# A change to a kernel

A Trainium2 kernel in raw Bass. Each change is traced through the code before it is run; then its result is given, and at the end why.

## The inputs

From the reference program:

~~~python
D_MODEL = 1024
BATCH = 1
SEQ = 256
DEPTH = 2
GRID_W = 64
CTX_LEN = 256
HEAD_DIM = 64
MIX_WIDTH = D_MODEL
N_MIX_HEADS = MIX_WIDTH // HEAD_DIM
N_DIR = 2
RET_HEADS = N_MIX_HEADS // 4
RET_WIDTH = RET_HEADS * HEAD_DIM
RET_CHUNK = 128
GDN_HEADS = N_MIX_HEADS // 4
GDN_WIDTH = GDN_HEADS * HEAD_DIM
GDN_CHUNK = 64
GDN_CONV = 5
SWA_HEADS = N_MIX_HEADS - RET_HEADS - GDN_HEADS
SWA_KV_HEADS = SWA_HEADS // 4
SWA_GROUP = SWA_HEADS // SWA_KV_HEADS
SWA_WIDTH = SWA_HEADS * HEAD_DIM
SWA_KV_WIDTH = SWA_KV_HEADS * HEAD_DIM
WINDOW = 128
ATTN_BLOCK = 128
ROPE_BASE = 10000.0
RET_COLS = 4 * RET_WIDTH
GDN_COLS = 4 * GDN_WIDTH + 2 * N_DIR * GDN_HEADS
SWA_COLS = SWA_WIDTH + 2 * SWA_KV_WIDTH
IN_COLS = RET_COLS + GDN_COLS + SWA_COLS
DENSE_FF = 2816
N_EXPERTS = 8
TOP_K = 2
EXPERT_FF = 3584
MOE_BLOCK = 128
N_DENSE_LAYERS = (DEPTH + 1) // 2
N_MOE_LAYERS = DEPTH // 2
EPS = 1e-6
kernel_name = 'hybrid_retention_deltanet_swa_moe_dit'
~~~

The reference program's inputs, by name, type and shape:

~~~text
x: float32 [1, 256, 1024]
c: float32 [1, 1024]
ctx: float32 [1, 256, 1024]
c_ctx: float32 [1024]
ada_w: float32 [2, 1024, 6144]
ada_b: float32 [2, 6144]
norm1_g: float32 [2, 1024]
w_in: float32 [2, 1024, 2832]
ret_decay: float32 [2, 2, 4]
ret_gn_g: float32 [2, 256]
gdn_conv_w: float32 [2, 5, 768]
gdn_a_log: float32 [2, 2, 4]
gdn_dt_bias: float32 [2, 2, 4]
gdn_norm_g: float32 [2, 64]
swa_sink: float32 [2, 8]
w_out: float32 [2, 1024, 1024]
norm2_g: float32 [2, 1024]
ffn_w1: float32 [1, 1024, 2816]
ffn_w3: float32 [1, 1024, 2816]
ffn_w2: float32 [1, 2816, 1024]
router_w: float32 [1, 1024, 8]
moe_w1: float32 [1, 8, 1024, 3584]
moe_w3: float32 [1, 8, 1024, 3584]
moe_w2: float32 [1, 8, 3584, 1024]
final_g: float32 [1024]
~~~

## The kernel

This version passes the check below. Parts that the changes do not touch are left out, as marked.

~~~python
from contextlib import ExitStack
import numpy as np
import concourse.bass as bass
from concourse import mybir
F32 = mybir.dt.float32
I32 = mybir.dt.int32
ALU = mybir.AluOpType
ACT = mybir.ActivationFunctionType
AX_X = mybir.AxisListType.X
P = 128
D = 1024
DT = D // P
CTX = 256
LAT = 256
TOK = CTX + LAT
# ... lines 16 to 19 left out
CHUNK = 64
# ... lines 21 to 24 left out
GROUP = 32
GROUPS = (3, 1, 4, 3, 3, 3, 3, 1)
BY_COUNT = (5, 0, 2, 3, 4, 1, 6)
SPILL = 5
# ... lines 29 to 34 stand in the diff
NEG = -1e30
SLOT = 4096
COND = 38
# ... lines 38 to 45 left out
CONST = {}
_at = 0
for _name, _n in (("ident", P), ("ones", P), ("eps", 1), ("expert", 8), ("token", 2), ("turn_at", 7), ("room", 8), ("fold", 8), ("centre", P), ("head2", 2), ("incl0", P), ("incl1", P), ("half0", 1),
                  ("half1", 1), ("neg0", CHUNK), ("neg1", CHUNK), ("eye", CHUNK), ("before", P), ("iota", P), ("same", P),
                  ("level", 6 * CHUNK), ("keep", 5 * CHUNK), ("tri", 2 * CHUNK), ("diff", 512), ("diag2", 512),
                  ("band", 512), ("cos", LAT), ("sin", LAT)):
    CONST[_name] = (_at, _n)
    _at += _n
NCONST = _at
# ... lines 55 to 59 left out
V_ADAB, V_N1, V_N2, V_CONV, V_RETG, V_FIN, V_GDNG, V_C, V_CC, NVEC = 0, 48, 56, 64, 94, 96, 104, 105, 113, 121
def const_table():
# ... lines 62 to 66 left out
    row, col = r[:, None], r[None, :]
    same = row // CHUNK == col // CHUNK
# ... lines 69 to 109 left out
class Ledger:
    def __init__(self, nc, ctx, known):
        self.nc, self.ctx, self.known = nc, ctx, known
        self.sems, self.count, self.at = {}, {}, {}
    def sem(self, name):
        if name not in self.sems:
            self.sems[name] = self.ctx.enter_context(self.nc.semaphore(name))
        return self.sems[name]
    def mark(self, name, key, n=1):
        self.count[name] = self.count.get(name, 0) + n
        assert (name, key) not in self.at, (name, key)
        self.at[name, key] = self.count[name]
        return self.sem(name), n
    def when(self, name, key):
        if self.known is None:
            return self.sem(name), 1
        return self.sem(name), self.known.at[name, key]
    def note(self, name, key, value):
        assert (name, key) not in self.at, (name, key)
        self.at[name, key] = value
    def noted(self, name, key, default):
        return self.at.get((name, key), default) if self.known is None else self.known.at[name, key]
def build(nc, A, out, ctab, known):
    ctx = ExitStack()
    with ctx:
        L = Ledger(nc, ctx, known)
        mark, when = L.mark, L.when
        def sb(name, n, dt=F32):
            return ctx.enter_context(nc.sbuf_tensor(name, [P, n], dt))
        ring = sb("ring", NSLOT * SLOT)
        xT = sb("xT", DT * TOK)[:, :].rearrange("p (k n) -> p k n", k=DT)
# ... lines 141 to 143 left out
        table = sb("table", NCONST)
        work = sb("work", 6192)
        gates = sb("gates", 2048)
# ... lines 147 to 151 left out
        one = sb("one", 1)
# ... lines 153 to 155 left out
        psum = [ctx.enter_context(nc.psum_tensor(f"bank{i}", [P, 512], F32)) for i in range(8)]
# ... lines 157 to 159 left out
        ident = const("ident")
# ... lines 161 to 170 left out
        carve.at = SLOT
# ... lines 172 to 180 left out
        carve.at = 0
# ... lines 182 to 290 left out
        def in_dst(i, m, n):
# ... lines 292 to 295 left out
            to = zgate if name == "gvz" else rgate if name == "rvg" else sq if name == "sq" else rqk
# ... lines 297 to 304 left out
        osb = work[:, 0:2048]
        yrow = work[:, 2048:3072]
        wpick = work[:, 3072:4096]
        spread = work[:, 4096:5120]
# ... lines 309 to 351 left out
        assert sm_at[0] <= 616, sm_at
# ... lines 353 to 361 left out
        less, cmp1, cmp2 = (rts(64).rearrange("p (e f) -> p e f", e=8) for _ in range(3))
        rank, over, nm1, wsum, place, intf = rts(8), rts(8), rts(2), rts(2), rts(24), rts(EXPERTS + SPILL)
        nm4, over2, at2, n_spill, n_spill2 = rts(SPILL), rts(8), rts(8), rts(1), rts(1)
# ... lines 365 to 371 stand in the diff
        decayed = tmpB[:, 256:512].rearrange("p (d i n) -> p d i n", d=2, i=2)
        vnew = tmpA[:, 0:256]
        BOTH = [(t, d) for t in range(TT) for d in range(2)]
        def step_decay(n):
            at = [2 * (4 * d + t) * 2 + 2 * c for d, (t, c) in enumerate(steps(d)[n] for d in range(2))]
            apart = at[1] - at[0]
            x = small[:, sdec_at + at[0]:sdec_at + at[0] + 2 * apart].rearrange("p (d x) -> p d x", d=2)
            return x[:, :, 0:2].unsqueeze(3).broadcast_to([P, 2, 2, HD])
        VEC = [vecT[:, l * P:(l + 1) * P] for l in range(2)]
        modv = [m[:, :].rearrange("p (m v) -> p m v", v=2) for m in mods]
# ... lines 382 to 395 left out
        for l in range(2):
# ... lines 397 to 416 left out
            if l == 0:
                s = 3
                for half, (f0, f1) in enumerate(FF_PARTS):
                    for f in range(f0, f1, 2):
                        v = kslot(s)
                        load(("up", f), s, [(v[:, :, 0:256], wtile(A["ffn_w1"][0], f * P, 256)),
                                            (v[:, :, 256:512], wtile(A["ffn_w3"][0], f * P, 256))])
                        s = 7 - s
                    n = f1 - f0
                    for p in range(DT // 2):
                        v = slot(s)[:, 0:n * 2 * P].rearrange("p (q n) -> p q n", q=n)
                        load(("down", half, p), s, [(v, A["ffn_w2"][0][f0 * P:f1 * P, p * 2 * P:(p + 1) * 2 * P].rearrange(
                            "(q p) n -> p q n", p=P))])
                        s = 7 - s
        phase_done = ctx.enter_context(nc.semaphore("phase_done"))
        AFTER_PHASE = {("up", 0): 2}
        SUMS_LEAVE = {("gqk", 1): "up_sums", ("gvz", 1): ("down_sums", 1), ("kvab", 1): ("down_sums", 0)}
        moe_used = ctx.enter_context(nc.semaphore("moe_used"))
        moe_piece_full = [ctx.enter_context(nc.semaphore(f"moe_piece_full{s}")) for s in range(PIECE_SEMS)]
# ... lines 436 to 447 stand in the diff
            order = []
            for c in chunks:
# ... lines 450 to 453 left out
        NPIECE = len(stream(WHOLE))
# ... lines 455 to 486 left out
        FIXED = len(fixed_order)
# ... lines 488 to 490 left out
        def is_static(u):
            return type(u) is int and u < STATIC
# ... lines 493 to 525 left out
        def multiplied_before(u):
            return per_item(u, lambda g, n: g * n, 4 * len(WHOLE))
# ... lines 528 to 531 left out
        def wait_up(eng, u, kind, i, g):
            G, cs = groups(u), chunks_of(u)
            if g == G - 1:
                eng.wait_ge(moe_used, done_at(u, kind, cs[i]))
            else:
                eng.wait_ge(moe_up_done, ups_before(u) + ((2 * i + (kind == "w3")) * (G - 1) + g + 1))
        def groups(u):
            return GROUPS[PLAN[u][0]] if is_static(u) else 4
# ... lines 540 to 542 left out
        def open_bank(pe, key, b):
            if uses[b]:
                pe.wait_ge(L.sem(f"bank_read{b}"), uses[b])
            uses[b] += 1
            L.note("bank", key, b)
            L.note("turn", key, uses[b])
            return psum[b]
# ... lines 550 to 556 left out
        def filled(key):
            return mark(f"bank_full{L.at['bank', key]}", key)
        def bank(key):
            return psum[L.noted("bank", key, 0)]
        def full(key):
            return when(f"bank_full{L.noted('bank', key, 0)}", key)
        def read(key):
            assert key not in was_read, key
            was_read.add(key)
            return L.sem(f"bank_read{L.noted('bank', key, 0)}"), 1
        def drained(key):
            return L.sem(f"bank_read{L.noted('bank', key, 0)}"), L.noted("turn", key, 1)
# ... lines 569 to 582 left out
        def _(sp):
# ... lines 584 to 588 left out
            for key, s, pieces in loads:
# ... lines 590 to 592 left out
                if s in held:
                    sp.wait_ge(*when(*L.noted("released", held[s], ("bank_full0", "-"))))
                if key in SUMS_LEAVE:
                    sp.wait_ge(*when(*L.noted("released", SUMS_LEAVE[key], ("bank_full0", "-"))))
                if key in AFTER_PHASE:
                    sp.wait_ge(phase_done, 4 * AFTER_PHASE[key])
                for i, (dst, src) in enumerate(pieces):
                    sp.dma_start(dst, src).then_inc(
# ... lines 601 to 603 left out
            def expert(u, e):
                first_item = type(u) is int and u == 0
# ... lines 606 to 610 left out
                for n, (kind, c, b) in order:
                    dst = memory(u, n)
                    if first_item and before_load(u, n) == 0:
                        if n == UNREAD[0]:
                            sp.wait_ge(*full(("u", 1, 3)))
                        elif n == 0:
                            for d in range(2):
                                sp.wait_ge(*full(("go", 1, d, steps(d)[7][0])))
                        s = fixed_place[n][1] % RING // SLOT
                        if s in held:
                            sp.wait_ge(*when(*L.noted("released", held[s], ("bank_full0", "-"))))
                    else:
                        if first_item and n == first_in_rows:
                            sp.wait_ge(rows_stored, 32)
                        sp.wait_ge(moe_used, before_load(u, n))
# ... lines 626 to 632 left out
                    sp.dma_start(dst, src).then_inc(piece_sem(u, n), 16)
# ... lines 634 to 636 left out
            assert sorted(2 * SLOT + base for base in (0, 8192, GDIR, GDIR + 8192)) == \
                sorted(fixed_place[n][1] % RING for n in UNREAD)
            first_in_rows = [place[0] for place in fixed_place].index(0)
            for u in range(STATIC):
                if u == 1:
                    sp.wait_ge(ints_ready, 1)
                i = column(u)
                expert(u, sp.value_load(ints[0:1, i:i + 1], min_val=0, max_val=EXPERTS - 1) if u else 0)
            n_over = sp.value_load(ints[0:1, 0:1], min_val=0, max_val=SPILL)
            with sp.Fori(0, SPILL) as o:
                with sp.If(o < n_over):
                    e = sp.value_load(ints[0:1, bass.ds(o + EXPERTS, 1)], min_val=0, max_val=EXPERTS - 1)
                    sp.wait_ge(moe_used, pieces_before(o + STATIC))
                    sp.dma_start(hrow, token_rows.rearrange("(t p) n -> p t n", p=P)).then_inc(rows_stored, 16)
# ... lines 651 to 659 stand in the diff
            ada_bank = [None]
            def product(key, banks=range(8)):
                banks = [b for b in banks if b != ada_bank[0]]
                rot[0] += 1
                return open_bank(pe, key, banks[rot[0] % len(banks)])
            def mm(o, w, x, start=True, stop=True):
                return nc.tensor.matmul(o, w, x, start=start, stop=stop)
            def turn(o, x, n=P):
                return nc.tensor.transpose(o, x, ident[0:n, 0:n])
            def turn_vectors(l):
                pe.wait_ge(*when(f"vec_in{l}", l))
                o = product(("vec", l))
                turn(o[:, 0:NVEC], vrows[0:NVEC, l * P:(l + 1) * P], NVEC).then_inc(*filled(("vec", l)))
# ... lines 673 to 1065 left out
            CHUNKS = (slice(0, CHUNK), slice(CHUNK, P))
            def delta(l):
# ... lines 1068 to 1115 left out
                eye = const("eye")
# ... lines 1117 to 1122 left out
                for p in range(2):
                    for crossed in (True, False):
                        for c, cs in enumerate(CHUNKS):
                            to = CHUNKS[1 - c] if crossed else cs
# ... lines 1127 to 1464 left out
            def phase_leave(last):
                pe.wait_ge(*full_here(last))
                pe.sem_inc(phase_done, 1)
# ... lines 1468 to 1470 left out
                return L.sem(f"bank_full{L.at['bank', key]}"), L.at[f"bank_full{L.at['bank', key]}", key]
# ... lines 1472 to 1542 left out
            def turn_fetched(u):
                n = GROUP * groups(u)
                pe.wait_ge(rows_fetched, 16 * u)
# ... lines 1546 to 1550 left out
            def index_sums():
                pe.wait_ge(index_picked, 2 * (EXPERTS - 1))
                for col in range(1, EXPERTS):
                    for t in range(2):
                        ins = mm(psum[7][:, col - 1:col], index_pick(col, t), const("token")[:, t:t + 1], t == 0, t == 1)
                ins.then_inc(index_summed, 1)
            def scatter(u):
                pe.wait_ge(moe_y_ready, u + 1)
                pe.wait_ge(moe_spread_ready, u + 1)
                G = groups(u)
                for g in range(G):
                    for half in range(2):
                        for j in range(4):
                            rows_of = slice(GROUP * j, GROUP * j + GROUP)
                            ins = mm(psum[4 + j][:, half * 256:(half + 1) * 256],
# ... lines 1566 to 1571 stand in the diff
                first_item = type(u) is int and u == 0
                order = {k: n for n, k in enumerate(stream(cs))}
                def piece(kind, c, b):
# ... lines 1575 to 1577 left out
                def up(kind, i, between={}):
                    c = cs[i]
                    n = STRIP[c]
                    for k in range(DT):
# ... lines 1582 to 1584 left out
                        for g in range(G):
                            if k == 0:
                                if kind == "w3" and G > 1:
                                    pe.wait_ge(moe_silu_ready, done0 + (i * G + g + 1))
                                elif i:
                                    pe.wait_ge(moe_hid_ready, done0 + ((i - 1) * G + g + 1))
# ... lines 1591 to 1598 left out
                        ins.then_inc(moe_used, 1)
                def down(i, between={}):
                    c = cs[i]
                    last = down_pieces(c) - 1
                    for b in range(last + 1):
                        if b in between:
                            between[b]()
                        if first_item and (i, b) == (0, 0):
                            pe.wait_ge(index_ready, 1)
                        w = piece("w2", c, b).rearrange("p (q n) -> p q n", q=2)
                        by_group = [(q, g) for g in range(G) for q in range(2)]
                        for q, g in by_group if b == 0 else sorted(by_group):
                            if (b, q) == (0, 0):
                                pe.wait_ge(moe_hidT_ready, done0 + (i * G + g + 1))
                            for s in range(4):
                                ins = mm(psum[6 + g // 2][GROUP * s:GROUP * (s + 1), g % 2 * 256:(g % 2 + 1) * 256],
                                         hid_turned(c, b, q, g),
                                         w[:, q, s * 256:(s + 1) * 256],
                                         (i, b, q) == (0, 0, 0) and g % 2 == 0,
# ... lines 1618 to 1624 stand in the diff
                        g, t = divmod(x, 2)
                        ins = turn(psum[4 + x // 4][:, x % 4 * P:(x % 4 + 1) * P],
                                   wpick[:, (t * 4 + g) * P:(t * 4 + g + 1) * P])
                    ins.then_inc(moe_spread, 1)
                def next_rows():
# ... lines 1630 to 1635 stand in the diff
                up("w3", 0)
                if first_item:
                    index_sums()
                if len(cs) == 2:
                    up("w1", 1)
                    up("w3", 1)
                    down(0, {6: turn_spread})
                    down(1, {0: next_rows})
# ... lines 1644 to 1672 stand in the diff
            def fn(o, i, f, **kw):
                return nc.scalar.activation(o, i, f, **kw)
            def preload_sqrt():
                step(fn(one[:, 0:1], eps, ACT.Sqrt))
            act.dma_start(table[:, 0:NEARLY], ctab[:, 0:NEARLY]).then_inc(*mark("early_in", 0, 16))
            def by_row(ap):
                return ap.rearrange("(r p) -> r p", p=P)
            def vectors(l):
                def vec(r, n, src, last=False):
                    act.dma_start(vrows[r:r + n, l * P:(l + 1) * P], src)\
                        .then_inc(*mark(f"vec_in{l}", l if last else (l, r), 16))
                vec(V_ADAB, 48, by_row(A["ada_b"][l]))
                vec(V_N1, 8, by_row(A["norm1_g"][l]))
                vec(V_N2, 8, by_row(A["norm2_g"][l]))
                vec(V_CONV, 30, A["gdn_conv_w"][l].rearrange("a (c p) -> (a c) p", p=P))
                vec(V_RETG, 2, by_row(A["ret_gn_g"][l]))
                vec(V_FIN, 8, by_row(A["final_g"]))
                for p in range(2):
                    act.dma_start(vrows[V_GDNG:V_GDNG + 1, l * P + p * HD:l * P + (p + 1) * HD],
                                  A["gdn_norm_g"][l:l + 1, :]).then_inc(*mark(f"vec_in{l}", (l, "g", p), 16))
# ... lines 1693 to 1695 left out
            for k in range(1, DT, 2):
                act.wait_ge(*full(("x", k)))
                fn(xT[:, k, :], bank(("x", k))[:, :], ACT.Copy).then_inc(*read(("x", k)))
# ... lines 1699 to 1712 left out
            def ada_rows(l, g):
# ... lines 1714 to 1716 left out
                fn(arow[:, :], bank(("ada", l, g))[:, :], ACT.Copy).then_inc(*read(("ada", l, g)))
            def norm(n, lo=0):
# ... lines 1719 to 1721 left out
                for k in range(DT - 2 if n == 2 else 0, DT):
# ... lines 1723 to 1726 left out
                    fn(squares(n)[:, k, lo:TOK], xT[:, k, lo:TOK], ACT.Square).then_inc(*mark("square", (n, k)))
# ... lines 1728 to 1749 left out
            def norm_by_half():
                ctx_cols, lat_cols = slice(0, CTX), slice(CTX, TOK)
                preload_sqrt()
                def square(k, cols, ready, name, at):
                    act.wait_ge(*ready)
                    fn(squares(1)[:, k, cols], xT[:, k, cols], ACT.Square).then_inc(*mark(name, at))
# ... lines 1756 to 1761 left out
                for k in range(4):
                    square(k, slice(0, TOK), drained(("wo", 0, k)), "square", (1, k))
# ... lines 1764 to 1767 left out
                fn(root[:, 0:2], bank(("ss_ctx", 1))[:, 0:2], ACT.Sqrt, bias=eps, scale=1.0 / D).then_inc(*read(("ss_ctx", 1)))
# ... lines 1769 to 1778 left out
                fn(first[0], bank(key)[:, 0:CTX], ACT.Copy).then_inc(*read(key))
# ... lines 1780 to 1865 left out
            def window(l):
# ... lines 1867 to 1883 left out
                for j in range(len(pairs) + LAG + 2):
# ... lines 1885 to 1889 left out
                    if j < len(pairs):
# ... lines 1891 to 1893 left out
                        for p in range(2):
# ... lines 1895 to 1898 left out
                            fn(prob(i, nk), bank(("sc", l, j, p))[:, 0:nk], ACT.Exp, scale=SCALE, bias=nmx[:, one_col],
                               accum_out=rsm[:, one_col]).then_inc(*read(("sc", l, j, p)))
# ... lines 1901 to 1955 left out
            def delta(l):
                def copy_out(key, dst, n=512):
                    act.wait_ge(*full(key))
                    fn(dst, bank(key)[:, 0:n], ACT.Copy).then_inc(*read(key))
                for t, d in BOTH:
                    key = ("kq", l, d, t)
                    act.wait_ge(*full(key))
                    fn(gKQ(d, t), bank(key)[:, :].rearrange("p (x n) -> p x n", x=2), ACT.Copy).then_inc(*read(key))
# ... lines 1964 to 1980 left out
                for p in range(2):
# ... lines 1982 to 1984 left out
                    fn(gCrossed(p), bank(key)[:, :].rearrange("p (t x) -> p t x", t=2), ACT.Copy).then_inc(*read(key))
                def first_sums(half, p):
# ... lines 1987 to 1989 left out
                    fn(gS(half, p), bank(key)[:, :], ACT.Copy).then_inc(*read(key))
# ... lines 1991 to 2014 left out
            def ffn():
                for half, (f0, f1) in enumerate(FF_PARTS):
                    for f in range(f0, f1, 2):
                        for w in range(2):
                            u = (f, w)
                            if f:
                                act.wait_ge(*full(("h1", u)))
                                act.wait_ge(*drained(("h2", (f - 2, w)) if f > f0 else ("y6", (0, 2 + w))))
                                fn(first[w], bank(("h1", u))[:, 0:CTX], ACT.Copy).then_inc(*read(("h1", u)))
# ... lines 2024 to 2028 left out
                    for p in range(DT // 2):
                        key = ("y1", (half, p))
                        if (half, p) != (1, DT // 2 - 1):
                            act.wait_ge(*full(key))
                            act.wait_ge(*drained(("y6", (half, p - 2)) if p >= 2 else ("h6", (f1 - 2, p))))
                            fn(first[p % 2], bank(key)[:, 0:CTX], ACT.Copy).then_inc(*read(key))
                        if half and p:
                            act.wait_ge(*when("down_done", (1, p - 1)))
                            for k in (2 * p - 2, 2 * p - 1):
                                fn(squares(2)[:, k, :], xT[:, k, :], ACT.Square).then_inc(*mark("square", (2, k)))
            def phase_leave():
                step(fn(one[:, 0:1], eps, ACT.Copy))
                settle()
                act.sem_inc(phase_done, 1)
            def phase_enter(k):
                act.wait_ge(phase_done, 4 * k)
            for l in range(2):
# ... lines 2046 to 2057 left out
                delta(l)
                delta_finish(l)
                if l == 0:
# ... lines 2061 to 2069 stand in the diff
                    norm(3, CTX)
                if l == 0:
                    ffn()
            for q in range(2):
                for t in range(2):
                    key = ("row", t, q)
                    act.wait_ge(*full(key))
                    fn(hrow[:, t, q * 512:(q + 1) * 512], bank(key)[:, :], ACT.Copy).then_inc(*read(key))
            for t in range(2):
                for q in range(2):
                    act.wait_ge(*drained(("row", t, q)))
                act.dma_start(token_rows[t * P:(t + 1) * P, :], hrow[:, t, :]).then_inc(rows_stored, 16)
# ... lines 2082 to 2086 left out
            fn(one[:, 0:1], eps, ACT.Copy).then_inc(*mark("route_exp", 0))
            def rows_out(u):
                n = GROUP * groups(u)
                for q in range(2):
                    act.wait_ge(moe_gathered, u * 2 + (q + 1))
                    fn(hg[:, 4 * q:4 * q + 4, 0:n], psum[q][:, :].rearrange("p (k n) -> p k n", k=4)[:, :, 0:n],
                       ACT.Copy).then_inc(moe_rows_ready, 1)
            def item(u):
                G, cs, done0 = groups(u), chunks_of(u), multiplied_before(u)
                def silu(i):
                    n = STRIP[cs[i]]
                    if i or not (type(u) is int and u == 0):
                        act.wait_ge(moe_hidT_ready, done0 + i * G)
                    for g in range(G):
                        wait_up(act, u, "w1", i, g)
                        fn(hid[:, g * STRIP[0]:g * STRIP[0] + n], up_bank(u, "w1", g)[:, 0:n], ACT.Silu).then_inc(moe_silu_ready, 1)
                def spread_out():
                    act.wait_ge(moe_spread, u + 1)
                    for at in range(0, G * 256, 512):
                        to = min(G * 256, at + 512)
                        ins = fn(spread[:, at:to], psum[4 + at // 512][:, 0:to - at], ACT.Copy)
                    ins.then_inc(moe_spread_ready, 1)
# ... lines 2109 to 2114 stand in the diff
            for u in range(STATIC):
                item(u)
            act.wait_ge(ints_ready, 1)
            n_over = act.value_load(ints[0:1, 0:1], min_val=0, max_val=SPILL)
            with act.Fori(0, SPILL) as o:
                with act.If(o < n_over):
# ... lines 2121 to 2136 stand in the diff
            step, settle = stepper(dve, "dve_step")
            def halves(lo):
                return ([(slice(0, CTX), 1)] if lo == 0 else []) + [(slice(CTX, TOK), 0)]
            v.memset(cond[:, :], 0.0).then_inc(*mark("cond_zero", 0))
            def vectors(l):
                dve.wait_ge(*full(("vec", l)))
                v.tensor_copy(VEC[l][:, 0:NVEC], bank(("vec", l))[:, 0:NVEC]).then_inc(*read(("vec", l)))
            for k in range(0, DT, 2):
                dve.wait_ge(*full(("x", k)))
                v.tensor_copy(xT[:, k, :], bank(("x", k))[:, :]).then_inc(*read(("x", k)))
            vectors(0)
            def ada(l, g):
# ... lines 2149 to 2151 left out
                ms = slice(16 * g, 16 * g + 16)
# ... lines 2153 to 2182 left out
            def norm(n, lo=0):
# ... lines 2184 to 2192 left out
                for k in range(DT):
                    last = k == DT - 1
# ... lines 2195 to 2203 left out
                dve.sem_inc(*read(key))
# ... lines 2205 to 2289 left out
            def in_pairs(lo, hi):
                for i in range(lo, hi):
# ... lines 2292 to 2295 left out
                    if name in ("sq", "rqk"):
                        pair_done(dve, i)
                        to, mkey = (sq, "sq_ready") if name == "sq" else (rqk, "rqk_ready")
# ... lines 2299 to 2775 left out
            def ffn():
# ... lines 2777 to 2780 left out
                for half, (f0, f1) in enumerate(FF_PARTS):
                    for f in range(f0, f1, 2):
                        pair = hid_pair(f - f0)
                        for w in range(2):
                            u = (f, w)
                            to = pair if w else gate
# ... lines 2787 to 2979 left out
            def picks(u):
                n = GROUP * groups(u)
                for t in range(2):
                    v.tensor_scalar(pick[:, t * P:t * P + n], const("iota")[:, 0:n],
                                    itemf[:, bass.ds(column(u) + t * (ITEMS + 1), 1)],
                                    itemf[:, bass.ds(column(u) + (2 + t) * (ITEMS + 1), 1)],
                                    ALU.is_equal, ALU.mult).then_inc(moe_picks, 1)
            def weighted_picks(u):
                G = groups(u)
                for t in range(2):
                    v.tensor_scalar(wpick[:, t * 512:t * 512 + G * P].rearrange("p (g j s) -> p g j s", g=G, j=4),
# ... lines 2991 to 2994 left out
                                    ALU.is_equal, ALU.mult).then_inc(moe_picks, 1)
            picks(0)
            step(v.reduce_max(nm1, lgts, AX_X))
            dve.wait_ge(moe_picks, 2)
            dve.sem_inc(moe_sel_ready, 1)
# ... lines 3000 to 3078 left out
            for t in range(2):
                step(v.tensor_tensor(items[:, t, 8:8 + SPILL], items[:, t, 8:8 + SPILL], nm4, ALU.subtract))
            step(v.memset(intf[:, 0:1], 0.0))
            settle()
            step(v.tensor_tensor(c1, which, intf[:, 0:8].unsqueeze(1).broadcast_to([P, SPILL, 8]), ALU.mult))
# ... lines 3084 to 3089 left out
            for col in range(1, EXPERTS):
                for t in range(2):
                    v.tensor_scalar(index_pick(col, t), const("iota"),
                                    itemf[:, bass.ds(col + t * (ITEMS + 1), 1)],
                                    itemf[:, bass.ds(col + (2 + t) * (ITEMS + 1), 1)],
# ... lines 3095 to 3101 stand in the diff
                                                 scalar=modv[1][:, 40 + k, 0:1], in1=xT[:, k, CTX:TOK],
                                                 op0=ALU.mult, op1=ALU.add)
                    if k % 2:
                        ins.then_inc(moe_added, 1)
            def item(u, deferred):
                G, cs, done0 = groups(u), chunks_of(u), multiplied_before(u)
                def multiply(i):
                    n = STRIP[cs[i]]
                    for g in range(G):
                        wait_up(dve, u, "w3", i, g)
                        dve.wait_ge(moe_silu_ready, done0 + (i * G + g + 1))
                        x = hid[:, g * STRIP[0]:g * STRIP[0] + n]
                        v.tensor_tensor(x, x, up_bank(u, "w3", g)[:, 0:n], ALU.mult).then_inc(moe_hid_ready, 1)
                        dve.wait_ge(moe_hid_ready, done0 + (i * G + g + 1))
                        for lo, hi, to in hid_blocks(cs[i], g):
                            for q in range(2):
                                ins = v.transpose(to[:, :, q, :], x[:, lo * HD:hi * HD].rearrange(
                                    "p (x r q) -> p x q r", r=GROUP, q=2)[:, :, q, :])
                        ins.then_inc(moe_hidT_ready, 1)
                def next_picks():
                    weighted_picks(u)
                    picks(u + 1)
                    dve.wait_ge(moe_picks, u * 4 + 6)
                    dve.sem_inc(moe_sel_ready, 1)
                if deferred:
                    add_rows(u - 1)
# ... lines 3128 to 3130 left out
                if type(u) is int and u == 0:
                    dve.wait_ge(index_summed, 1)
                    v.tensor_copy(moe_index[:, :], psum[7][:, 0:EXPERTS - 1]).then_inc(index_ready, 1)
                if len(cs) == 2:
# ... lines 3135 to 3140 stand in the diff
                    ins = v.tensor_copy(yrow[:, at:to], psum[6 + at // 512][:, 0:to - at])
# ... lines 3142 to 3157 stand in the diff
                v.tensor_tensor(final_root[:, t:t + 1], power[:, t, 0:1], power[:, t, 1:2], ALU.add)\
                    .then_inc(*mark("mean_square", t))
            for t in range(2):
                dve.wait_ge(*when("final_root", t))
# ... lines 3162 to 3173 stand in the diff
            step, settle = stepper(pool, "pool_step")
            def conv(l):
                pool.wait_ge(*(when("down_done", (1, DT // 2 - 1)) if l else full(("ss", 0))))
# ... lines 3177 to 3209 left out
            def phase_leave():
                step(g.memset(poolone[:, :], 0.0))
                settle()
                pool.sem_inc(phase_done, 1)
# ... lines 3214 to 3263 left out
            pool.wait_ge(rows_stored, 32)
            pool.wait_ge(index_ready, 1)
            for u in range(1, STATIC):
# ... lines 3267 to 3269 left out
                g.indirect_dma_start(fetched[0:n, :], None, token_rows,
                                     bass.IndirectOffsetOnAxis(ap=moe_index[0:n, col - 1:col], axis=0))\
                    .then_inc(rows_fetched, 16)
# ... lines 3273 to 3277 left out
def kernel(**inputs):
# ... lines 3279 to 3285 left out
    for _ in range(2):
        nc = _bacc.Bacc("TRN2", target_bir_lowering=False, num_devices=1)
        A = {n: nc.dram_tensor(f"in_{n}_dram", inputs[n].shape, _mybir.dt.float32, kind="ExternalInput").ap()
             for n in _INS}
        table = nc.dram_tensor("const_table", (P, NCONST), _mybir.dt.float32, kind="ExternalInput").ap()
# ... lines 3291 to 3294 left out
~~~

## The check

Each version is built for the chip and then run in the instruction-level simulator with its race detector on. The run must end, and the outputs must be finite and agree with the reference within bounds. A version can fail by a data race, a semaphore race, a deadlock, NaN or inf, wrong values, a read of memory that it has not written, or a refusal by the build. The simulator fills memory that was never written with NaN and refuses most reads of bytes that still belong to an earlier tile.

## Change 1, to the kernel above

~~~diff
--- before.py
+++ after.py
@@ -29,6 +29,8 @@
 WHOLE = (0, 1)
 PLAN = ((0, WHOLE), (7, (0,)), (3, WHOLE), (4, WHOLE), (5, WHOLE), (1, (1,)), (2, (0,)), (7, (1,)), (2, (1,)), (6, WHOLE), (1, (0,)))
 STATIC = len(PLAN)
+LAST = STATIC - 1
+ROWS_AT = 1
 ITEMS = EXPERTS + SPILL
 STRIP = (512, 384)
 FIRST_COL = (0, 4 * STRIP[0])
@@ -365,7 +367,14 @@
         itemf = small[:, 352:352 + 6 * (ITEMS + 1)]
         items = itemf.rearrange("p (i u) -> p i u", i=6)
         poolone = sb("poolone", 1)
-        final_gain = xT[:, 0:4, 0:CTX]
+        OUT_BANK = {(0, 0): 2, (0, 1): 3, (1, 0): 5, (1, 1): 0}
+        same_at, centre_at = CONST["same"][0], CONST["centre"][0]
+        gain_rows = (table[:, same_at:same_at + 512], table[:, centre_at:centre_at + 512])
+        gate_rows = table[:, same_at + 512:same_at + 768]
+        assert centre_at + 512 <= CONST["eye"][0] and same_at + 768 <= CONST["tri"][0]
+        assert GROUPS[PLAN[LAST][0]] == 1 and len(PLAN[LAST][1]) == 1 and GROUPS[PLAN[ROWS_AT][0]] == 1 and len(PLAN[ROWS_AT][1]) == 1
+        def x_rows(t, q):
+            return xT[:, 2 * (2 * t + q):2 * (2 * t + q) + 2, CTX:TOK]
         power = rt[:, 0:4].rearrange("p (t q) -> p t q", t=2)
         final_root, final_rstd = rt[:, 4:6], rt[:, 6:8]
         states = tmpB[:, 0:256].rearrange("p (d i n) -> p d i n", d=2, i=2)
@@ -436,12 +445,14 @@
         moe_up_done = ctx.enter_context(nc.semaphore("moe_up_done"))
         (moe_sel_ready, moe_gathered, moe_rows_ready, moe_spread, moe_spread_ready, moe_silu_ready,
          moe_hid_ready, moe_hidT_ready, moe_y_ready, moe_scattered, moe_added, ints_ready,
-         out_stored, moe_picks, rows_stored, index_picked, index_summed, index_ready, rows_fetched) = [
+         out_stored, moe_picks, rows_stored, index_picked, index_summed, index_ready, rows_fetched,
+         last_rows_made, last_rows_kept, moe_y_rest, x_rows_kept, x_scattered) = [
              ctx.enter_context(nc.semaphore(n)) for n in (
              "moe_sel_ready", "moe_gathered", "moe_rows_ready", "moe_spread", "moe_spread_ready",
              "moe_silu_ready", "moe_hid_ready", "moe_hidT_ready", "moe_y_ready",
              "moe_scattered", "moe_added", "ints_ready", "out_stored", "moe_picks",
-             "rows_stored", "index_picked", "index_summed", "index_ready", "rows_fetched")]
+             "rows_stored", "index_picked", "index_summed", "index_ready", "rows_fetched",
+             "last_rows_made", "last_rows_kept", "moe_y_rest", "x_rows_kept", "x_scattered")]
         def down_pieces(c):
             return 8 if c == 0 else 6
         def stream(chunks):
@@ -651,9 +662,10 @@
                     expert(o + STATIC, e)
             for t in range(2):
                 for q in range(2):
-                    sp.wait_ge(*drained(("out", t, q)))
-                sp.dma_start(out[0, t * P:(t + 1) * P, :], osb[:, t * D:(t + 1) * D]).then_inc(out_stored, 16)
-            sp.wait_ge(out_stored, 32)
+                    sp.wait_ge(*when("out_row", (t, q)))
+                    at = t * D + q * 512
+                    sp.dma_start(out[0, t * P:(t + 1) * P, q * 512:(q + 1) * 512], osb[:, at:at + 512]).then_inc(out_stored, 16)
+            sp.wait_ge(out_stored, 64)
         @block.tensor
         def _(pe):
             rot = [0]
@@ -1566,6 +1578,44 @@
                                      yrow[rows_of, g * 256 + half * P:g * 256 + (half + 1) * P],
                                      spread[rows_of, g * 256:(g + 1) * 256], g == 0 and half == 0, g == G - 1 and half == 1)
                 ins.then_inc(moe_scattered, 1)
+            def gain_and_gate():
+                for q in range(2):
+                    for j in range(4):
+                        k = 4 * q + j
+                        ins = mm(psum[2 + q][:, j * P:(j + 1) * P], VEC[1][:, V_FIN + k:V_FIN + k + 1].to_broadcast([P, P]), ident,
+                                 j == 0, j == 3)
+                    ins.then_inc(last_rows_made, 1)
+                for k in range(DT):
+                    j, at = k // 2, k % 2 * P
+                    ins = mm(psum[5][GROUP * j:GROUP * (j + 1), at:at + P], modv[1][:, 40 + k, 0:1].to_broadcast([P, GROUP]), ident,
+                             k % 2 == 0, k % 2 == 1)
+                ins.then_inc(last_rows_made, 1)
+            def turn_x():
+                for (t, q), b in OUT_BANK.items():
+                    if b == 0:
+                        pe.wait_ge(moe_hid_ready, multiplied_before(LAST) + 1)
+                    for j in range(4):
+                        mm(psum[b][:, j * P:(j + 1) * P], xT[:, 4 * q + j, CTX + t * P:CTX + (t + 1) * P], ident, j == 0, False)
+            def scatter_rows(u):
+                again = not is_static(u)
+                if again:
+                    pe.wait_ge(moe_y_rest, u - STATIC + 2)
+                else:
+                    pe.wait_ge(moe_y_ready, u + 1)
+                pe.wait_ge(moe_spread_ready, u + 1)
+                G = groups(u)
+                for t in range(2):
+                    for q in range(2):
+                        o = psum[OUT_BANK[t, q]]
+                        if again:
+                            mm(o[:, :].rearrange("p (a b) -> p a b", a=2), ident, x_rows(t, q), True, False)
+                        for g in range(G):
+                            for j in (2 * q, 2 * q + 1):
+                                rows_of = slice(GROUP * j, GROUP * j + GROUP)
+                                ins = mm(o[:, j % 2 * 256:(j % 2 + 1) * 256],
+                                         spread[rows_of, g * 256 + t * P:g * 256 + (t + 1) * P],
+                                         yrow[rows_of, g * 256:(g + 1) * 256], False, g == G - 1 and j % 2 == 1)
+                    ins.then_inc(x_scattered, 1)
             def item(u, deferred):
                 G = groups(u)
                 cs, done0 = chunks_of(u), multiplied_before(u)
@@ -1618,7 +1668,7 @@
                                          (i, b, q) == (len(cs) - 1, last, 1) and (g % 2 == 1 or g == G - 1))
                         ins.then_inc(moe_used, 1)
                 def turn_spread():
-                    if not first_item:
+                    if is_static(u) and not first_item:
                         pe.wait_ge(moe_added, u * 4)
                     pe.wait_ge(moe_sel_ready, u + 2)
                     for x in range(2 * G):
@@ -1630,6 +1680,8 @@
                     if type(u) is int and u + 1 < STATIC:
                         pe.wait_ge(moe_hid_ready, done0 + (len(cs) - 1) * G + min(G, 2))
                         turn_fetched(u + 1)
+                if type(u) is int and u == ROWS_AT + 1:
+                    pe.wait_ge(last_rows_kept, 3)
                 up("w1", 0)
                 if deferred:
                     scatter(u - 1)
@@ -1644,29 +1696,26 @@
                 else:
                     turn_spread()
                     next_rows()
+                    if u == ROWS_AT:
+                        gain_and_gate()
+                    if u == LAST:
+                        turn_x()
                     down(0)
             pe.wait_ge(moe_sel_ready, 1)
             gather(0)
             for u in range(STATIC):
                 item(u, u > 0)
-            scatter(STATIC - 1)
+            scatter_rows(LAST)
             pe.wait_ge(ints_ready, 1)
             n_over = pe.value_load(ints[0:1, 0:1], min_val=0, max_val=SPILL)
             with pe.Fori(0, SPILL) as o:
                 with pe.If(o < n_over):
                     pe.wait_ge(moe_hid_ready, multiplied_before(o + STATIC))
                     pe.wait_ge(rows_stored, o * 16 + 48)
+                    pe.wait_ge(x_rows_kept, o + 1)
                     gather(o + STATIC)
                     item(o + STATIC, False)
-                    scatter(o + STATIC)
-            for q in range(2):
-                pe.wait_ge(*when("final_rows", q))
-                for t in range(2):
-                    key = ("out", t, q)
-                    o = open_bank(pe, key, 2 * t + q)
-                    for j in range(4):
-                        ins = turn(o[:, j * P:(j + 1) * P], xT[:, 4 * q + j, CTX + t * P:CTX + (t + 1) * P])
-                    ins.then_inc(*filled(key))
+                    scatter_rows(o + STATIC)
         @block.scalar
         def _(act):
             step, settle = stepper(act, "act_step")
@@ -2061,9 +2110,6 @@
                     ada_rows(1, 2)
                 phase_leave()
                 phase_enter(2 * l + 2)
-                if l:
-                    act.dma_start(final_gain, A["final_g"].rearrange("(a b) -> a b", a=4).partition_broadcast(P))\
-                        .then_inc(*mark("gain_in", 0, 16))
                 if l == 0:
                     norm_by_half()
                 else:
@@ -2109,6 +2155,10 @@
                 for i in range(len(cs)):
                     silu(i)
                 spread_out()
+                if type(u) is int and u == ROWS_AT:
+                    for i, (to, bank_of, n) in enumerate(((gain_rows[0], 2, 512), (gain_rows[1], 3, 512), (gate_rows, 5, 256))):
+                        act.wait_ge(last_rows_made, i + 1)
+                        fn(to, psum[bank_of][:, 0:n], ACT.Copy).then_inc(last_rows_kept, 1)
                 if type(u) is int and u + 1 < STATIC:
                     rows_out(u + 1)
             rows_out(0)
@@ -2121,16 +2171,21 @@
                     rows_out(o + STATIC)
                     item(o + STATIC)
             preload_sqrt()
-            for q in range(2):
-                for t in range(2):
-                    key = ("out", t, q)
-                    act.wait_ge(*full(key))
-                    fn(gates[:, (2 * t + q) * 512:(2 * t + q + 1) * 512], bank(key)[:, :], ACT.Square,
-                       accum_out=power[:, t, q:q + 1]).then_inc(*mark("power", (t, q)))
-            for t in range(2):
+            def square_row(t, q):
+                fn(gates[:, (2 * t + q) * 512:(2 * t + q + 1) * 512], psum[OUT_BANK[t, q]][:, :], ACT.Square,
+                   accum_out=power[:, t, q:q + 1]).then_inc(*mark("power", (t, q)))
+            def root_row(t):
                 act.wait_ge(*when("mean_square", t))
                 fn(final_root[:, t:t + 1], final_root[:, t:t + 1], ACT.Sqrt, bias=eps, scale=1.0 / D)\
                     .then_inc(*mark("final_root", t))
+            act.wait_ge(x_scattered, n_over * 2 + 1)
+            square_row(0, 0)
+            square_row(0, 1)
+            act.wait_ge(x_scattered, n_over * 2 + 2)
+            square_row(1, 0)
+            root_row(0)
+            square_row(1, 1)
+            root_row(1)
         @block.vector
         def _(dve):
             v = nc.vector
@@ -3095,7 +3150,7 @@
                                     ALU.is_equal, ALU.mult).then_inc(index_picked, 1)
             def add_rows(u):
                 dve.wait_ge(moe_scattered, u + 1)
-                if not (type(u) is int and u == 0):
+                if u:
                     dve.wait_ge(moe_added, u * 4)
                 for k in range(DT):
                     ins = v.scalar_tensor_tensor(out=xT[:, k, CTX:TOK], in0=psum[4 + k // 2][:, k % 2 * LAT:(k % 2 + 1) * LAT],
@@ -3135,6 +3190,8 @@
                     next_picks()
                 for i in range(1, len(cs)):
                     multiply(i)
+                if not is_static(u) or u == LAST:
+                    return
                 dve.wait_ge(moe_used, pieces_before(u) + len(stream(cs)))
                 for at in range(0, G * 256, 512):
                     to = min(G * 256, at + 512)
@@ -3142,16 +3199,23 @@
                 ins.then_inc(moe_y_ready, 1)
             for u in range(STATIC):
                 item(u, u > 0)
-            add_rows(STATIC - 1)
+            def gated_rows(overs):
+                dve.wait_ge(moe_used, overs * NPIECE + FIXED)
+                v.tensor_tensor(yrow[:, 0:256], psum[6][:, 0:256], gate_rows, ALU.mult).then_inc(moe_y_ready, 1)
+                v.tensor_tensor(yrow[:, 256:512], psum[6][:, 256:512], gate_rows, ALU.mult)
+                v.tensor_tensor(yrow[:, 512:1024].rearrange("p (g n) -> p g n", g=2), psum[7][:, :].rearrange("p (g n) -> p g n", g=2),
+                                gate_rows.unsqueeze(1).broadcast_to([P, 2, 256]), ALU.mult).then_inc(moe_y_rest, 1)
             n_over = dve.value_load(ints[0:1, 0:1], min_val=0, max_val=SPILL)
+            dve.wait_ge(last_rows_kept, 3)
             with dve.Fori(0, SPILL) as o:
                 with dve.If(o < n_over):
+                    gated_rows(o)
+                    dve.wait_ge(x_scattered, o * 2 + 2)
+                    for (t, q), b in OUT_BANK.items():
+                        ins = v.tensor_copy(x_rows(t, q), psum[b][:, :].rearrange("p (a b) -> p a b", a=2))
+                    ins.then_inc(x_rows_kept, 1)
                     item(o + STATIC, False)
-                    add_rows(o + STATIC)
-            for q in range(2):
-                dve.wait_ge(moe_added, n_over * 4 + 4 * STATIC - 2 + 2 * q)
-                dve.sem_inc(*mark("final_rows", q))
-            dve.wait_ge(*when("gain_in", 0))
+            gated_rows(n_over)
             for t in range(2):
                 for q in range(2):
                     dve.wait_ge(*when("power", (t, q)))
@@ -3162,12 +3226,9 @@
                 step(v.reciprocal(final_rstd[:, t:t + 1], final_root[:, t:t + 1]))
                 settle()
                 for q in range(2):
-                    key = ("out", t, q)
-                    dve.wait_ge(*full(key))
-                    v.scalar_tensor_tensor(out=osb[:, t * D + q * 512:t * D + (q + 1) * 512].rearrange("p (a b) -> p a b", a=2),
-                                           in0=bank(key)[:, :].rearrange("p (a b) -> p a b", a=2),
-                                           scalar=final_rstd[:, t:t + 1], in1=final_gain[:, 2 * q:2 * q + 2, :],
-                                           op0=ALU.mult, op1=ALU.mult).then_inc(*read(key))
+                    v.scalar_tensor_tensor(out=osb[:, t * D + q * 512:t * D + (q + 1) * 512], in0=psum[OUT_BANK[t, q]][:, :],
+                                           scalar=final_rstd[:, t:t + 1], in1=gain_rows[q],
+                                           op0=ALU.mult, op1=ALU.mult).then_inc(*mark("out_row", (t, q)))
         @block.gpsimd
         def _(pool):
             g = nc.gpsimd
~~~

### Trace

1. Hunks, in order.
 - Constants `LAST` = 10 and `ROWS_AT` = 1.
 - `final_gain` goes; `OUT_BANK`, `gain_rows`, `gate_rows` (columns of `table`) and `x_rows` (in `xT`) arrive.
 - Five semaphores are added.
 - SP: four half-row stores wait on `out_row`; the final wait becomes 64.
 - PE: `gain_and_gate` (banks 2, 3, 5), `turn_x` (2, 3, 5, 0) and `scatter_rows`; `turn_spread` waits on `moe_added` only for static items; item 2 waits on `last_rows_kept`; the loop and tail change.
 - ACT: the gain DMA is removed, three copies to `table` added, the tail reordered.
 - DVE: `item` returns early for the last and overflow items; `gated_rows`, `x_rows` copies and a new tail.

2. Table space. From `same`: 128 + 384 + 320 = 832 columns before `tri`; 768 are used. From `centre`: 128+2+128+128+1+1+64+64 = 516 before `eye`; 512 are used. Both asserts hold. `iota`, `before`, `ident` and `token` lie outside. Does any later reader use the overwritten columns? The printed readers of constants after item 1 use `iota`, `ident` and `eps`, and `eps` lies outside too. ACT writes only after `last_rows_made`, which follows PE's `moe_sel_ready` wait, hence DVE's routing. The other readers belong to earlier mixer phases in the printed code.

3. Plan shapes. `PLAN[10]=(1,(0,))` and `PLAN[1]=(7,(0,))`; `GROUPS[1]` = `GROUPS[7]` = 1, one chunk each. The shape assert holds and both items take the `else` branch where the new calls stand.

4. `gain_and_gate`. With `VEC[1][:, V_FIN+k]` broadcast to [P,P] as stationary and `ident` moving, `out[m,n]` = gain_k[n]: a row on every partition. `V_FIN` is loaded by `vec(V_FIN, 8, ...)` for both layers. For bank 5, k = 0..7 goes to partitions 32*(k//2), columns 128*(k%2). `down` puts output columns s*256.. on partitions 32*s, so `gate_rows` matches strip by strip. Starts: j = 0 clears banks 2 and 3; each even k clears only its own quadrant of bank 5. By the Trainium skill's PSUM page, `first_mm` clears the bank over the written quadrants, so the later flagless writes overwrite.

5. Are banks 2, 3, 5 free in item 1? `next_rows` has waited `moe_hid_ready`, so item 1's ups are consumed. Item 0's ups were consumed before its `down(1)`, through `moe_hidT_ready`. Bank 5's scatter of item 0 is drained by `moe_added` 4. Item 1's spread uses x = 0, 1, bank 4 only. ACT copies after 1, 2, 3 of `last_rows_made`; item 2 on PE waits `last_rows_kept` 3 before touching those banks. ACT's next step `rows_out(2)` comes after the copies, and PE's gather precedes `gain_and_gate`. No cycle.

6. `turn_x` in item 10. `turn_spread` waited `moe_added` 40: ten `add_rows` of four increments, u = 0..9. So `xT` is final and bank 5 is drained. Bank 2 from item 9 (G = 3) was consumed before item 9's `down(1)`. Bank 0 waits `multiplied_before(10)+1`, met by item 10's one multiply, which does not depend on `down`. `up_bank` is left out, so w3's bank for G = 1 is not visible; no printed line places it on 2, 3 or 5.

7. `scatter_rows(10)`. `moe_y_ready` gets ten increments from items 0..9; the first `gated_rows` gives 11, after `yrow[:, 0:256]`. G = 1 reads only those columns, and the two later DVE writes go to columns 256..1023. `spread` 11 comes from item 10. Strip j lands in bank q = j//2 at columns 256*(j%2): D columns 256*j, right. All start flags are False, so it adds onto `turn_x`'s data.

8. Does `gated_rows` read unwritten PSUM? With G = 1, `down` writes only `psum[6][:, 0:256]`. The rest of bank 6 and bank 7 hold scatter(9)'s full 512 columns; clearing bits leaves data. Those products are finite and unread. Each instruction has one PSUM input, which is legal.

9. Row tiles. In the old scatter each 32-row strip j had its own bank `4 + j`. Now j = 0 and 1, at partitions 0 and 32, write one bank across all quadrants, back to back. The Trainium skill's PSUM page says different row tiles writing one bank × quadrant at the same time collide. No wait separates them. Their columns are disjoint and they share one queue; the TensorE page says matmuls start and complete in order but also that different row groups overlap. A checker that models row-tile concurrency would object; a per-engine detector would see two ordered instructions. This stays open.

10. Overflow loop, o = 0. DVE: `gated_rows(0)`, wait `x_scattered` 2, copy four banks to `x_rows`, `x_rows_kept` 1, then the item. PE waits `x_rows_kept` 1 before gathering into banks 0 and 1, so the kept banks are not overwritten early. `scatter_rows(11)` waits `moe_y_rest` 2, given by the next `gated_rows` (in iteration 1 or the tail). There `ident` times `x_rows` restores each bank with start True and N = 512. Iteration o = 1 waits `x_scattered` 4, which that scatter reaches. For o = 4, the wait is 10 and PE's is `moe_y_rest` 6 from the tail call. Counts close. `yrow` is rewritten only after the previous `x_scattered` wait.

11. The dropped `moe_added` wait for overflow items: their spread goes to banks 4 and 5. Bank 5 was copied by DVE before `x_rows_kept`; bank 4 was read before `moe_spread_ready`. It closes.

12. Tail. ACT waits `n_over*2+1`, squares banks 2 and 3 while PE is on 5 and 0, then `n_over*2+2`. `root_row(0)` needs `mean_square` 0, which needs only power (0,0) and (0,1). DVE's t = 1 mean waits for power (1,1), and ACT reaches that after root 0. No cycle. `out_row` marks follow t, q order; 4 stores × 16 = 64. DVE writes `osb` only after every power mark, hence after all PE work. The removed `gain_in` and `final_rows` have no printed waiter left.

13. Weighing. Values, counts and orders close through the printed lines. The riskiest new access is the pair of row tiles in one output bank: PE queue order stands for it, without a semaphore. If it is reported, the result would be a bank conflict. The more likely forecast is that it passes.

Verdict before the run: it passes the check (chance of passing: 66 in 100).

### Result

The version failed with a data race.

~~~text
PsumBankConflict: PSUM bank conflict (core 0): PE WRITE(bank2) and the earlier PE WRITE(bank2) both use PSUM bank 2, partitions 0-31, and nothing orders them: the earlier instruction is PE instruction #10048 and engine PE is only synchronized with PE instructions through #10047. PSUM collision: two Tensor Engine matmuls from different row tiles (stationary operands at SBUF partitions 0 and 32, tiling mode 32x128) write the same PSUM bank quadrant (partitions 0-127 and 0-127) without ordering. The PE array runs different row tiles of one tiling mode concurrently; on trn2 this is NRT error 1004 (PSUM_COLLISION) at 4 or more fp32 columns per matmul and silently wrong sums at 1-2 columns.
Prior Instruction I-14274 :  PE Matmult wait:S[moe_spread_ready]>=11 out=[dt.float32@bank2_set:[[512, 128], [1, 256]]] in=[dt.float32@work_set+2048:[[6192, 32], [1, 256]], dt.float32@work_set+4096:[[6192, 32], [1, 128]]] start_tensor_calc=False stop_tensor_calc=False tile_size=(32, 128) tile_position=(0, 0) 
Current Instruction I-14275 :  PE Matmult out=[dt.float32@bank2_set+256:[[512, 128], [1, 256]]] in=[dt.float32@work_set+200192:[[6192, 32], [1, 256]], dt.float32@work_set+202240:[[6192, 32], [1, 128]]] start_tensor_calc=False stop_tensor_calc=True tile_size=(32, 128) tile_position=(32, 0) 
~~~

## Trying a fix

Step 9 already found this fault. In `scatter_rows(LAST)`, j = 0 (I-14274, tile position (0, 0), waiting `moe_spread_ready` >= 11) and j = 1 (I-14275, position (32, 0)) write bank 2, partitions 0-127. PE queue order does not suffice; a completion wait must separate the two row tiles.

~~~diff
--- before.py
+++ after.py
@@ -447,5 +447,5 @@
          moe_hid_ready, moe_hidT_ready, moe_y_ready, moe_scattered, moe_added, ints_ready,
          out_stored, moe_picks, rows_stored, index_picked, index_summed, index_ready, rows_fetched,
-         last_rows_made, last_rows_kept, moe_y_rest, x_rows_kept, x_scattered) = [
+         last_rows_made, last_rows_kept, moe_y_rest, x_rows_kept, x_scattered, x_first_tiles) = [
              ctx.enter_context(nc.semaphore(n)) for n in (
              "moe_sel_ready", "moe_gathered", "moe_rows_ready", "moe_spread", "moe_spread_ready",
@@ -453,5 +453,5 @@
              "moe_scattered", "moe_added", "ints_ready", "out_stored", "moe_picks",
              "rows_stored", "index_picked", "index_summed", "index_ready", "rows_fetched",
-             "last_rows_made", "last_rows_kept", "moe_y_rest", "x_rows_kept", "x_scattered")]
+             "last_rows_made", "last_rows_kept", "moe_y_rest", "x_rows_kept", "x_scattered", "x_first_tiles")]
         def down_pieces(c):
             return 8 if c == 0 else 6
@@ -1605,16 +1605,22 @@
                 pe.wait_ge(moe_spread_ready, u + 1)
                 G = groups(u)
-                for t in range(2):
-                    for q in range(2):
-                        o = psum[OUT_BANK[t, q]]
-                        if again:
-                            mm(o[:, :].rearrange("p (a b) -> p a b", a=2), ident, x_rows(t, q), True, False)
-                        for g in range(G):
-                            for j in (2 * q, 2 * q + 1):
-                                rows_of = slice(GROUP * j, GROUP * j + GROUP)
-                                ins = mm(o[:, j % 2 * 256:(j % 2 + 1) * 256],
+                for side in range(2):
+                    if side:
+                        pe.wait_ge(x_first_tiles, u - STATIC + 2)
+                    for t in range(2):
+                        for q in range(2):
+                            o = psum[OUT_BANK[t, q]]
+                            if again and side == 0:
+                                mm(o[:, :].rearrange("p (a b) -> p a b", a=2), ident, x_rows(t, q), True, False)
+                            j = 2 * q + side
+                            rows_of = slice(GROUP * j, GROUP * j + GROUP)
+                            for g in range(G):
+                                ins = mm(o[:, side * 256:(side + 1) * 256],
                                          spread[rows_of, g * 256 + t * P:g * 256 + (t + 1) * P],
-                                         yrow[rows_of, g * 256:(g + 1) * 256], False, g == G - 1 and j % 2 == 1)
-                    ins.then_inc(x_scattered, 1)
+                                         yrow[rows_of, g * 256:(g + 1) * 256], False, g == G - 1 and side == 1)
+                        if side:
+                            ins.then_inc(x_scattered, 1)
+                    if side == 0:
+                        ins.then_inc(x_first_tiles, 1)
             def item(u, deferred):
                 G = groups(u)
~~~

Each pass gives a bank one row tile, and PE waits for the first pass before the second. The count is 1 for `LAST` and o + 2 for overflow, as the wait asks; `x_scattered` keeps two increments per item. The remaining risks are one more semaphore, the full-height `ident` product directly before a 32-row tile, and a fault in the tail that this one hid. Both tilings differ in mode, so a pass is likelier. Chance of passing: 74 in 100.

The patched version passed the check.

The run confirms that the wait cures the reported fault; the patched version was not run on a chip. The single `x_first_tiles` wait also holds bank 2's second strip until the first strips of banks 3, 5 and 0 are done, more order than that bank needs. The t = 0 products are no longer all issued before the first t = 1 product, but ACT may still square banks 2 and 3 beside the second strips of banks 5 and 0.

## Why change 1 failed

The deciding rule is in the message and in the Trainium skill's PSUM page: different row tiles of one tiling mode run concurrently and may not write one bank × quadrant together. Disjoint columns do not help. The pre-change `scatter` was protected because strip j wrote only `psum[4 + j]`. A chip would be harmed: the page gives error 1004 at 4 or more fp32 columns, and here there are 256. This version was not run on a chip.

The trace in hindsight. Step 9 found the pair and quoted the right rule, then left it open: "a per-engine detector would see two ordered instructions". Step 13 then set it aside with "PE queue order stands for it, without a semaphore". That assumed, without checking, that queue order between matmuls protects a shared bank. Its "Values, counts and orders close through the printed lines" is therefore false for the orders, and its forecast of a pass failed with it.

The pages cited in step 9 already settled it. The PSUM page leaves the synchronisation of different row tiles on one bank to software. In-order start and completion does not exclude overlap, since the tensor engine page has matmuls of different row groups running concurrently, their starts a few nanoseconds apart.

Step 7 reads the flags, counts and columns rightly, but its "it adds onto `turn_x`'s data" holds for each strip alone, not for two strips colliding in one bank. The counts of the overflow loop in step 10 agree with the printed code, and the patched version keeps them: two increments of `x_scattered` for each call of `scatter_rows`.

To carry over. When a change makes matmuls from different row tiles of one tiling mode write the same quadrant of one PSUM bank, look for a completion wait between them; TensorE queue order and disjoint columns do not protect them.
